# Up-projection phase: fixed homes for the raw pages, deeper prefetch and new job order in the side work that prepares the second token half, and a matching layout for the down phase

A Trainium2 kernel in Tile, reviewed for correctness before it was run.

## The reference

~~~python
import jax, jax.numpy as jnp
from jax import lax
import numpy as np
D_MODEL = 1024
BATCH = 1
SEQ = 2048
DEPTH = 1
GRID_W = 64
HEAD_DIM = 64
A_HEADS = D_MODEL // (2 * HEAD_DIM)
A_KV_HEADS = A_HEADS // 4
A_WINDOW = 128
A_BLOCK = 128
B_HEADS = D_MODEL // (2 * HEAD_DIM)
B_KH_MAX = 8
B_KW = 16
D_FF = 4 * D_MODEL
EPS = 1e-6
A_WIDTH = A_HEADS * HEAD_DIM
A_KV_WIDTH = A_KV_HEADS * HEAD_DIM
B_WIDTH = B_HEADS * HEAD_DIM
IN_WIDTH = A_WIDTH + 2 * A_KV_WIDTH + 3 * B_WIDTH + 2 * D_MODEL
kernel_name = "hybrid_window_gqa_natten_gated_encoder"
def rms_norm(x, g):
    xf = x.astype(jnp.float32)
    var = jnp.mean(xf * xf, axis=-1, keepdims=True)
    return (xf * lax.rsqrt(var + EPS)).astype(x.dtype) * g
def alibi_slopes(n):
    return 2.0 ** (-8.0 * jnp.arange(1, n + 1, dtype=jnp.float32) / n)
def windowed_gqa(q, k, v, sink):
    b, s, _, d = q.shape
    nb = s // A_BLOCK
    grp = A_HEADS // A_KV_HEADS
    qb = q.reshape(b, nb, A_BLOCK, A_KV_HEADS, grp, d)
    pad = ((0, 0), (A_BLOCK, A_BLOCK), (0, 0), (0, 0))
    kp = jnp.pad(k, pad)
    vp = jnp.pad(v, pad)
    slopes = alibi_slopes(A_HEADS).reshape(A_KV_HEADS, grp)
    sink_f = sink.astype(jnp.float32).reshape(A_KV_HEADS, grp)
    scale = d ** -0.5
    def block(i):
        qi = qb[:, i]
        ki = lax.dynamic_slice_in_dim(kp, i * A_BLOCK, 3 * A_BLOCK, axis=1)
        vi = lax.dynamic_slice_in_dim(vp, i * A_BLOCK, 3 * A_BLOCK, axis=1)
        q_pos = i * A_BLOCK + jnp.arange(A_BLOCK)
        k_pos = (i - 1) * A_BLOCK + jnp.arange(3 * A_BLOCK)
        dist = jnp.abs(q_pos[:, None] - k_pos[None, :])
        valid = (dist <= A_WINDOW) & (k_pos[None, :] >= 0) & (k_pos[None, :] < s)
        sc = jnp.einsum('bqkgd,bskd->bkgqs', qi, ki).astype(jnp.float32) * scale
        sc = sc - slopes[:, :, None, None] * dist.astype(jnp.float32)
        sc = jnp.where(valid, sc, -jnp.inf)
        sink_col = jnp.broadcast_to(sink_f[None, :, :, None, None], sc.shape[:-1] + (1,))
        p = jax.nn.softmax(jnp.concatenate([sc, sink_col], axis=-1), axis=-1)[..., :-1]
        return jnp.einsum('bkgqs,bskd->bqkgd', p.astype(v.dtype), vi)
    out = lax.map(block, jnp.arange(nb))
    return jnp.moveaxis(out, 0, 1).reshape(b, s, A_WIDTH)
def neighborhood_attn(q, k, v, rpb):
    b, s, h, d = q.shape
    rows = s // GRID_W
    kh = min(B_KH_MAX, rows)
    qg = q.reshape(b, rows, GRID_W, h, d)
    kg = k.reshape(b, rows, GRID_W, h, d)
    vg = v.reshape(b, rows, GRID_W, h, d)
    cols = jnp.arange(GRID_W)
    col_start = jnp.clip(cols - B_KW // 2, 0, GRID_W - B_KW)
    col_idx = col_start[:, None] + jnp.arange(B_KW)[None, :]
    dc = col_idx - cols[:, None] + (B_KW - 1)
    rpb_f = rpb.astype(jnp.float32)
    scale = d ** -0.5
    def row(r):
        r0 = jnp.clip(r - kh // 2, 0, rows - kh)
        kr = lax.dynamic_slice_in_dim(kg, r0, kh, axis=1)
        vr = lax.dynamic_slice_in_dim(vg, r0, kh, axis=1)
        kn = kr[:, :, col_idx]
        vn = vr[:, :, col_idx]
        qr = lax.dynamic_index_in_dim(qg, r, axis=1, keepdims=False)
        sc = jnp.einsum('bchd,brckhd->bhcrk', qr, kn).astype(jnp.float32) * scale
        dr = r0 + jnp.arange(kh) - r + (B_KH_MAX - 1)
        bias = rpb_f[:, dr[:, None, None], dc[None, :, :]]
        sc = sc + jnp.transpose(bias, (0, 2, 1, 3))[None]
        p = jax.nn.softmax(sc.reshape(b, h, GRID_W, kh * B_KW), axis=-1)
        p = p.reshape(b, h, GRID_W, kh, B_KW).astype(v.dtype)
        return jnp.einsum('bhcrk,brckhd->bchd', p, vn)
    out = lax.map(row, jnp.arange(rows))
    return jnp.moveaxis(out, 0, 1).reshape(b, s, B_WIDTH)
def setup_inputs(seed: int = 0) -> dict:
    key = jax.random.key(seed)
    ks = jax.random.split(key, 14)
    f32 = jnp.float32
    def nrm(k, shape, scale):
        return jax.random.normal(k, shape, f32) * scale
    return {
        "x": nrm(ks[0], (BATCH, SEQ, D_MODEL), 1.0),
        "norm_mix": 1.0 + nrm(ks[1], (DEPTH, D_MODEL), 0.02),
        "w_in": nrm(ks[2], (DEPTH, D_MODEL, IN_WIDTH), D_MODEL ** -0.5),
        "b_gate": nrm(ks[3], (DEPTH, 2 * D_MODEL), 0.01),
        "sink": nrm(ks[4], (DEPTH, A_HEADS), 0.5),
        "rpb": nrm(ks[5], (DEPTH, B_HEADS, 2 * B_KH_MAX - 1, 2 * B_KW - 1), 0.1),
        "w_proj_a": nrm(ks[6], (DEPTH, A_WIDTH, D_MODEL), A_WIDTH ** -0.5),
        "w_proj_b": nrm(ks[7], (DEPTH, B_WIDTH, D_MODEL), B_WIDTH ** -0.5),
        "w_out": nrm(ks[8], (DEPTH, D_MODEL, D_MODEL), D_MODEL ** -0.5),
        "norm_mlp": 1.0 + nrm(ks[9], (DEPTH, D_MODEL), 0.02),
        "w_up": nrm(ks[10], (DEPTH, D_MODEL, D_FF), D_MODEL ** -0.5),
        "w_down": nrm(ks[11], (DEPTH, D_FF, D_MODEL), D_FF ** -0.5),
        "norm_final": 1.0 + nrm(ks[12], (D_MODEL,), 0.02),
    }
def reference(x, norm_mix, w_in, b_gate, sink, rpb, w_proj_a, w_proj_b, w_out,
              norm_mlp, w_up, w_down, norm_final):
    b, s, _ = x.shape
    sizes = [A_WIDTH, A_KV_WIDTH, A_KV_WIDTH, B_WIDTH, B_WIDTH, B_WIDTH, D_MODEL, D_MODEL]
    offsets = [int(o) for o in np.cumsum(sizes)[:-1]]
    for l in range(DEPTH):
        h = rms_norm(x, norm_mix[l])
        z = h @ w_in[l]
        q_a, k_a, v_a, q_b, k_b, v_b, g_a, g_b = jnp.split(z, offsets, axis=-1)
        y_a = windowed_gqa(q_a.reshape(b, s, A_HEADS, HEAD_DIM),
                           k_a.reshape(b, s, A_KV_HEADS, HEAD_DIM),
                           v_a.reshape(b, s, A_KV_HEADS, HEAD_DIM), sink[l])
        y_b = neighborhood_attn(q_b.reshape(b, s, B_HEADS, HEAD_DIM),
                                k_b.reshape(b, s, B_HEADS, HEAD_DIM),
                                v_b.reshape(b, s, B_HEADS, HEAD_DIM), rpb[l])
        gates = jax.nn.sigmoid((jnp.concatenate([g_a, g_b], axis=-1) + b_gate[l])
                               .astype(jnp.float32)).astype(x.dtype)
        merged = (gates[..., :D_MODEL] * (y_a @ w_proj_a[l])
                  + gates[..., D_MODEL:] * (y_b @ w_proj_b[l]))
        x = x + merged @ w_out[l]
        h2 = rms_norm(x, norm_mlp[l])
        x = x + jnp.square(jax.nn.relu(h2 @ w_up[l])) @ w_down[l]
    return rms_norm(x, norm_final)
_drawn_inputs = setup_inputs
def setup_inputs(seed=0):
    import zlib
    import numpy as np
    out = dict(_drawn_inputs(seed))
    spreads = {}
    factors = {'norm_mix': 8.0,
     'b_gate': 39.19,
     'sink': 8.0,
     'rpb': 6.998,
     'norm_mlp': 9.203,
     'norm_final': 8.252}
    for name, (base, spread) in spreads.items():
        noise = np.random.default_rng([zlib.crc32(name.encode()), seed]).standard_normal(out[name].shape)
        drawn = base * np.exp(spread * noise) if base else spread * noise
        out[name] = __import__('jax').numpy.asarray(drawn.astype(out[name].dtype))
    for name, factor in factors.items():
        out[name] = (out[name] * factor).astype(out[name].dtype)
    return out
~~~

## The kernel before

This version passed the check below.

Parts that the change does not touch are left out, as marked.

~~~python
from contextlib import ExitStack, nullcontext
import concourse.bass as bass
import concourse.tile as tile
from concourse import mybir
from concourse.masks import make_identity
from concourse._compat import with_exitstack
F32 = mybir.dt.float32
F32R = mybir.dt.float32r
AF = mybir.ActivationFunctionType
ALU = mybir.AluOpType
PSUM = bass.MemoryType.PSUM
DRAM = bass.MemoryType.DRAM
D = 1024
S = 2048
HD = 64
AH = 8
BH = 8
FF = 4096
EPS = 1e-6
P = 128
KC = D // P
NB = 4
BT = 512
ROWS = 32
GW = 64
NEG = -1.0e30
O_QA, O_KA, O_VA, O_QB, O_KB, O_VB, O_GA, O_GB = 0, 512, 640, 768, 1280, 1792, 2304, 3328
B_R0 = [0, 4, 12, 20]
B_NR = [12, 16, 16, 12]
B_C0 = [0, 8, 24, 40]
B_W = [24, 32, 32, 24]
B_USE = [(0, 1), (0, 2), (0, 2), (1, 2), (1, 2), (2, 2), (2, 2), (3, 1)]
T_ROWS = 26
T_RO = 12
T_COFF = [8, 8, 8, 15]
T_W = [24, 32, 32, 24]
JT = [0, 1, 1, 2]
IT = [0, 1, 1, 2]
# ... lines 39 to 74 left out
def encoder_layer(ctx, tc, x, norm_mix, w_in, b_gate, sink, rpb, w_pa, w_pb, w_out,
                  norm_mlp, w_up, w_down, norm_final, dist_a, mask_b, out):
    nc = tc.nc
    V, A, G, PE, SY = nc.vector, nc.scalar, nc.gpsimd, nc.tensor, nc.sync
    def pool(name, side=None, space=None, stack=None):
        kw = {"reuse_waits": "tile"} if space is not DRAM else {}
        if side:
            kw["side"] = side
        if space:
            kw["space"] = space
        return (stack or ctx).enter_context(tc.tile_pool(name=name, bufs=1, **kw))
# ... lines 86 to 92 left out
    def psum(tag, bufs):
        n_ps[0] += 1
        return pps[tag].tile([P, 512], F32, tag=tag, bufs=bufs, name=f"{tag}_{n_ps[0]}")
    n_t = [0]
    def T(pl, shape, dt, tag, bufs):
        n_t[0] += 1
        pl = pl[tag] if isinstance(pl, dict) else pl
        return pl.tile(shape, dt, tag=tag, bufs=bufs, name=f"{tag}_{n_t[0]}")
    ident = cp.tile([P, P], F32, name="ident")
    make_identity(nc, ident)
    g_mix = cp.tile([P, KC], F32, name="g_mix")
    bg = cp.tile([P, 24], F32, name="bg")
    sink_t = cp.tile([P, AH], F32, name="sink_t")
    power = cr.tile([P, 1], F32, name="power")
    G.memset(power, -0.5)
    warm = cp.tile([P, 1], F32, name="warm")
# ... lines 109 to 115 left out
    qs_a = [[dp.tile([P, 4, 8, P], F32, name=f"qs_a{g}{m}") for m in range(2)] for g in range(2)]
    ks_a = [dp.tile([2, P, S // 2], F32, name=f"ks_a{m}") for m in range(2)]
    vs_a = [dp.tile([2, P, 8, P], F32, name=f"vs_a{m}") for m in range(2)]
    qs_b = [dp.tile([2, P, 4, 4, P], F32, name=f"qs_b{t}") for t in range(4)]
    ks_b = [dp.tile([2, P, S], F32, name=f"ks_b{t}") for t in range(4)]
    vs_b = [dp.tile([4 * GW, 4, 512], F32, name=f"vs_b{t}") for t in range(4)]
    h1d = [dp.tile([D, BT], F32, name=f"h1d{b}") for b in range(2)]
    zg = [[dp.tile([D, BT], F32, name=f"zg{b}{n}") for n in range(2)] for b in range(NB)]
    zp = [[dp.tile([P, BT], F32, name=f"zp{b}{f}") for f in range(8)] for b in range(NB)]
    h1s = {n: dp.tile([BT, BT], F32, name=f"h1sum{n}") for n in (5, 6, 7, 4)}
    y_a = [dp.tile([256, S], F32, name=f"y_a{g}") for g in range(2)]
    y_b = [dp.tile([P, S], F32, name=f"y_b{t}") for t in range(4)]
    x2d = [dp.tile([BT, D], F32, name=f"x2d{b}") for b in range(NB)]
    tabs = [dp.tile([BH, T_ROWS * w], F32, name=f"tab{n}") for n, w in enumerate((24, 32, 24))]
# ... lines 130 to 221 left out
    PAGE = [P, 4, BT]
# ... lines 223 to 230 left out
    def zbank(pl, bufs=1):
        n_ps[0] += 1
        return pl.tile([P, 512], F32, tag="b", bufs=bufs, name=f"zb_{n_ps[0]}")
# ... lines 234 to 265 left out
    ORDER = (1, 2, 5, 6, 7, 4, 3)
# ... lines 267 to 440 left out
    QUADS = [(O_KA, P), (O_QA, 256), (O_QB, 256), *gate_quads[:2], (O_KB, 256), (O_VB, 256), *gate_quads[2:]]
    SECOND = len(QUADS)
# ... lines 443 to 545 left out
    wo_d = {n: dp.tile([2, 2, P, 2, BT], F32, name=f"wo_d{n}") for n in range(1, 8)}
    def wo_parts(k, own):
        rows = [own(), own()]
        for p, r in enumerate(rows):
            SY.dma_start(r, w_out[0][(4 * p + k) * P : (4 * p + k + 1) * P, :])
        yield
        b11, b12, b21, b22 = (r[:, j * BT : (j + 1) * BT] for r in rows for j in range(2))
        t1, t3 = (t[:, j * BT : (j + 1) * BT] for t in (own(),) for j in range(2))
        def part(n, src):
            hi = in_c()
            A.copy(hi.bitcast(F32R), src)
            V.tensor_tensor(out=src.bitcast(F32R), in0=src, in1=hi, op=ALU.subtract)
            for z, t, queue in ((0, hi, A), (1, src, G)):
                queue.dma_start(wo_d[n][k // 2, k % 2][:, z], t)
        add(V, t1, b12, b11, ALU.subtract)
        yield
        add(V, t3, b22, b12, ALU.subtract)
        part(1, b11)
        yield
        add(V, b12, b22, t1, ALU.subtract)
        part(3, b22)
        yield
        add(V, b11, b21, b12, ALU.subtract)
        for n, src in ((2, b21), (5, t1), (7, t3), (6, b12), (4, b11)):
            part(n, src)
            yield
    def own():
        return T(xp, [P, D], F32, "xin", 3)
    def h1_sums(k):
        lo, hi = own(), own()
        for t, p in ((lo, 0), (hi, 1)):
            for j in range(2):
                SY.dma_start(t[:, j * BT : (j + 1) * BT], h1d[j][p * BT + k * P : p * BT + (k + 1) * P, :])
        b11, b12, b21, b22 = (t[:, j * BT : (j + 1) * BT] for t in (lo, hi) for j in range(2))
        for _ in range(3):
            yield
        with tc.issue_after(seeded[0]) if seeded[0] else nullcontext():
            for t, p in ((lo, 0), (hi, 1)):
                scaled(t, t, 4 * p + k)
        for n, out, x, y in ((5, b11, b12, b11), (7, b12, b22, b12), (6, b22, b22, b11), (4, b21, b21, b22)):
            yield
            add(V, out, x, y, ALU.subtract)
            G.dma_start(h1s[n][k * P : (k + 1) * P, :], out)
    def h1_page(n, src, p=None):
        pages = in_page[n](), in_page[n]()
        for half in range(2):
            t = own().rearrange("p (k c) -> p k c", k=2)
            SY.dma_start(t, src[half * 256 : (half + 1) * 256].rearrange("(k p) t -> p k t", p=P))
            h, l = (halves(page)[half] for page in pages)
            if p is None:
                split(t, h, l, V)
                continue
# ... lines 598 to 602 left out
    def h1_right(out):
        for n in ORDER_3:
            yield
            b, p = {1: (0, 0), 2: (0, 1), 3: (1, 1)}.get(n, (None, None))
            out[n] = h1_page(n, h1s[n]) if b is None else h1_page(n, h1d[b][p * BT : (p + 1) * BT], p)
    def h1_last(out):
        for _ in range(4):
            yield
        out["b12"] = h1_page(6, h1d[1][0:BT], 0)
    def in_turn(gens):
        for g in gens:
            yield from g
    right2, n_wo = {}, [0]
    prep = iter(())
    for q in range(2, len(QUADS)):
        if q != SECOND + 1:
            prep = iter(())
        steps, b0 = 1, 0
        if q == 5:
            prep = wo_parts(0, own)
        elif q in (6, 7):
            k = 2 * (q - 6)
            prep, steps = in_turn((h1_sums(k), h1_sums(k + 1))), 2
        elif q == SECOND - 1:
            prep = h1_right(right2)
        elif q == len(QUADS) - 1:
            prep = h1_last(right2)
        elif q >= SECOND and q != SECOND + 1:
            n_wo[0] += 1
            prep = wo_parts(n_wo[0], own)
        if q == SECOND:
            right, b0 = right2, 2
# ... lines 635 to 639 left out
        lf = list(in_left(ws, QUADS[q][1], (1, 2) if q == 2 else (), ORDER if q == 2 else ORDER_3))
        if q + 1 < len(QUADS):
            ws = in_weights(*QUADS[q + 1])
        if q in (3, 4):
            xt = x_tiles(xp, q - 1, 3)
        ops2.extend(lf if q == 2 else ())
        for n, _ in enumerate(quad2 if q == 2 else in_seeded(*QUADS[q], iter(lf), right, b0)):
            for _ in range(steps if q != SECOND or n % 2 else 0):
                next(prep, None)
            if q in (3, 4) and 1 <= n < 3:
# ... lines 650 to 656 left out
    hp = {2: [[right2[n][z] for n in (1, 2)] for z in range(2)],
          3: [[right2[n][z] for n in ("b12", 3)] for z in range(2)]}
    s_z.close()
    s_zp.close()
# ... lines 661 to 688 left out
    def attn_a(u, g, i):
        c0, c1 = (1 if i == 0 else 0), (2 if i == 15 else 3)
        lo, hi = c0 * P, c1 * P
        n = hi - lo
        if bias_a[g] is None:
            make_bias_a(g)
        base = (i - 1) * P
# ... lines 696 to 747 left out
    def behind(f=None):
        while lagged:
            lagged.pop(0)()
        if f:
            lagged.append(f)
    def chain(gens):
        for k, g in enumerate(gens):
            if k + 2 < len(gens):
                next(gens[k + 2])
            if 0 < k < len(gens) - 1:
                next(gens[k + 1])
            yield from g
    def drive(units, live, last, ahead=2):
        for u in units:
            next(u)
            live.append(u)
            if len(live) > ahead:
                next(live.pop(0), None)
        while last and live:
            next(live.pop(0), None)
        if last:
            behind()
    def paced(filler, given, total, span, lag, tail=0, last=False):
        while given[0] < total:
            at = given[0] * (span + lag) // (total - tail) - lag
            if at >= len(marks):
                if not last:
                    return
                at = len(marks) - 1
            now[0] = max(at, 0)
            with tc.issue_after(marks[at]) if at >= 0 else nullcontext():
# ... lines 779 to 787 left out
    def gate_tiles(*fs):
# ... lines 789 to 791 left out
        yield
        for b in (3, 2) if len(fs) > 1 else (2, 3):
            for f, hl in zip(fs, hls):
                ps = psum("mm", 1)
                yield from in_chunks(ps, hl, hp[b])
                if f not in zs:
                    zs[f] = T(wp, [P, 2, BT], F32, "z", 4)
                half_tanh(zs[f][:, b - 2], ps, f)
# ... lines 800 to 804 left out
    def y_pages(b0):
        at, n = now[0], 0
        for b in (b0, b0 + 1):
            ypages[b] = [in_page[(6, 3, 1, 2)[b]]() for _ in range(2)]
            for g in range(2):
                h, l = (halves(t)[g] for t in ypages[b])
                SY.dma_start(l.bitcast(F32), y_a[g][:, b * BT : (b + 1) * BT].rearrange("(c p) t -> p c t", p=P))
                with tc.issue_after(casts[min(at + 3 + n + n // 2, len(casts) - 1)]):
                    A.copy(h, l.bitcast(F32))
                    V.tensor_tensor(out=l, in0=l.bitcast(F32), in1=h.bitcast(F32), op=ALU.subtract)
                n += 1
    casts, now, v_loads, q_loads = [], [0], [], []
    def load_z(f, b, i, tied=True):
        z = T(wp, [P, 2, BT], F32, "z", 4)
        u = now[0] // 4 + 2
        with tc.issue_after(v_loads[u]) if tied and u < len(v_loads) else nullcontext():
            for j in range(2):
                SY.dma_start(z[:, j], zg[b + j][0][(f + i) * P : (f + i + 1) * P, :])
        return z
    def proj_tiles(f):
# ... lines 825 to 827 left out
        yield
        z_next = z_next or load_z(f, 0, 0)
        for b in (0, 2):
            for i in range(2):
# ... lines 832 to 911 left out
    def attn_b(n_u, h, j, k, bias):
# ... lines 913 to 948 left out
        def result(pair, kp, pieces, ph, pl):
# ... lines 950 to 952 left out
            for c, i0, ni, o in pieces:
                for z, src in enumerate((ph, pl)):
                    PE.matmul(po[0][:, i0 * P : (i0 + ni) * P], v[:kp, c, :],
                              src[:kp, o : o + ni * P], start=first[0], stop=(c == 7 and z == 1),
# ... lines 957 to 984 left out
    def all_b():
# ... lines 986 to 990 left out
        for h in range(BH):
            k = k_next
            for n, j in enumerate((0, 3, 1, 2) if h == 0 else range(4)):
                if j != 2:
                    if tables:
                        raws.append(load_raw(*tables.pop(0)))
                    bias = make_bias_b(raws.pop(0), JT[j])
                if n == (2 if h == 0 else 1) and h < BH - 1:
                    pieces = load_k(h + 1)
                if n > (h == 0) and h < BH - 1 or n == 0 and h == 1:
                    k_next = next(pieces)
                u = attn_b(4 * h + n, h, j, k, bias)
                next(u)
                yield u
    def ahead_of(units, n):
        ready = []
        for u in units:
            ready.append(u)
            if len(ready) > n:
                yield ready.pop(0)
        yield from ready
    units = ahead_of(all_b(), 1)
    drive((next(units) for _ in range(15)), live, False)
# ... lines 1014 to 1048 left out
    def bank_at(i):
        n_b[0] += 1
        return pms[i].tile([P, 512], F32, tag="b", bufs=1, name=f"b_{n_b[0]}")
    h2d = [dp.tile([D, BT], F32, name=f"h2d{b}") for b in range(NB)]
# ... lines 1053 to 1064 left out
    TWICE = (1, 2, 4)
    ats = [None] + [[dp.tile([P, 2, BT], F32, name=f"at{n}_{k}") for k in range(16 if n not in TWICE else 0)]
                    for n in range(1, 8)]
    at2 = {n: {p: [dp.tile([P, 2, BT], F32, name=f"at{n}_{p}_{k}") for k in range(4)] for p in ORDER_3}
           for n in TWICE}
    s_up = ExitStack()
    up_page, up_rings = {}, {}
    def in_rotation(rings):
        turn = [0]
        def tile(i=None):
            turn[0] += i is None
            return rings[(turn[0] - 1) % len(rings) if i is None else i]()
        return tile
    def up_homes(*tags):
        made = {}
        for t in tags:
            shape, dt, bufs = {"raw": (PAGE, F32, 5), "whla": ([P, 2, 4, 256], F32R, 1), "whlb": ([P, 2, 4, 256], F32R, 2),
                               "S": ([P, 4, 256], F32, 2), "rb": (PAGE, F32, 1), "chunk": ([P, 2, BT], F32, 2),
                               "c": ([P, BT], F32, 11)}.get(t, (PAGE, F32R, 2))
            if t == "raw":
                made[t] = in_rotation([ring(s_up, f"u{t}{i}", shape, dt, 1) for i in range(bufs)])
                continue
            made[t] = ring(s_up, f"u{t}", shape, dt, bufs)
            if t[:2] == "bh":
                up_page[int(t[2])] = made[t]
        up_rings.update(made)
    n_whl = [0]
    def up_whl():
        n_whl[0] += 1
        return (up_rings["whla"] if n_whl[0] % 3 == 1 else up_rings["whlb"])()
    def up_weights(q, behind=None, m=0):
        ws = []
        for p in range(2):
            w = up_rings["raw"](q % 2 * 2 + p if m else None)
            with tc.issue_after(behind) if behind else nullcontext():
                SY.dma_start(w, w_up[0][p * BT : (p + 1) * BT, q * BT : (q + 1) * BT].rearrange("(k p) f -> p k f", p=P))
            ws.append(w)
        return ws
    def up_left(ws, behind=None):
        out = {}
        for _ in up_left_steps(ws, out, behind):
            pass
        return out
    def up_left_steps(ws, out, behind=None, eng=V):
        a11, a21 = ws[0][:, :, 0:256], ws[0][:, :, 256:512]
        a12, a22 = ws[1][:, :, 0:256], ws[1][:, :, 256:512]
        def parts(src, eng):
            hl = up_whl()
            split(src, hl[:, 0], hl[:, 1], eng)
            return hl
        with tc.issue_after(behind) if behind else nullcontext():
            out[1] = parts(a11, V)
        yield
        s1 = up_rings["S"]()
        with tc.issue_after(behind) if behind else nullcontext():
            add(V, s1, a21, a22)
        out[5] = parts(s1, V)
        yield
        add(eng, a21, a11, a21, ALU.subtract)
        s2 = up_rings["S"]()
        add(eng, s2, a22, a21, ALU.subtract)
        out[6] = parts(s2, eng)
        yield
        out[2] = parts(a12, V)
        yield
        out[7] = parts(a21, V)
        yield
        out[4] = parts(a22, V)
        last_left[0] = rounded[0]
        yield
        add(V, a12, a12, s2, ALU.subtract)
        out[3] = parts(a12, V)
    h2s_d = {n: dp.tile([BT, BT], F32, name=f"h2sum{n}") for n in (5, 6, 7, 4)}
    h2p_d = {n: [dp.tile([BT, BT], F32, name=f"h2part{n}{z}") for z in range(2)] for n in (1, 5)}
    def by_gain(t, k):
        A.activation(t, t, AF.Copy, scale=g_mix[:, k : k + 1])
    def parts_ahead(n, k):
        src = h2d[2] if n == 1 else h2s_d[n]
        def load():
            t = up_rings["chunk"]()
            SY.dma_start(t[:, 0], src[k * P : (k + 1) * P, :])
            return t
        def work(t):
            lo, hi = t[:, 0], t[:, 1]
            yield
            yield
            if n == 1:
                by_gain(lo, k)
            A.copy(hi.bitcast(F32R), lo)
            V.tensor_tensor(out=lo.bitcast(F32R), in0=lo, in1=hi, op=ALU.subtract)
            for z, c in enumerate((hi, lo)):
                G.dma_start(h2p_d[n][z][k * P : (k + 1) * P, :], c)
        return load, work
    def ahead(k, own):
        def load():
            b = {}
            for p in range(2):
                t = own[:, p].rearrange("p (j c) -> p j c", j=2) if k % 2 == 0 else up_rings["chunk"]()
                b.update({(p, j): t[:, j] for j in range(2)})
            for j, p in ((0, 0), (1, 0), (1, 1), (0, 1)):
                SY.dma_start(b[p, j], h2d[2 + j][p * BT + k * P : p * BT + (k + 1) * P, :])
            return b
        def work(b):
            t1, t3, t2, t4 = b[0, 0], b[0, 1], b[1, 1], b[1, 0]
            for n, out, x, y in ((5, t1, t3, t1), (7, t3, t2, t3), (6, t2, t2, t1), (4, t4, t4, t2)):
                yield
                if n == 5:
                    for p, j in b:
                        by_gain(b[p, j], 4 * p + k)
                add(V, out, x, y, ALU.subtract)
                G.dma_start(h2s_d[n][k * P : (k + 1) * P, :], out)
        return load, work
    def turn(b, g, own):
        def load():
            t = up_rings["chunk"]().rearrange("p a c -> p (a c)").rearrange("p (t c) -> p t c", t=4)
            SY.dma_start(t, x2d[2 + b].rearrange("(t p) c -> p t c", p=P)[:, :, g * 256 : (g + 1) * 256])
            return t
        def work(part):
            yield
            yield
            for t in range(4):
                A.activation(part[:, t], part[:, t], AF.Copy, scale=late_rstd(b, t))
            turned_parts(h2d[2 + b], own, [part[:, t] for t in range(4)], g, G)
        return load, work
    def kept_ahead():
        own = up_rings["rb"]().rearrange("p (a k) c -> p a (k c)", a=2)
        jobs = [turn(b, g, own[:, b]) for g in (0, 2, 1, 3) for b in range(2)]
        jobs += [parts_ahead(1, k) for k in range(4)]
        jobs += [ahead(k, own) for k in range(4)]
        jobs += [parts_ahead(5, k) for k in range(4)]
        for _ in range(2):
            yield
        data = jobs[0][0]()
        for n, (load, work) in enumerate(jobs):
            if data is None:
                data = load()
                for _ in range(2):
                    yield
            steps = work(data)
            if 12 <= n < 16:
                for _ in range(2):
                    next(steps)
                    yield
            data = jobs[n + 1][0]() if n + 1 < len(jobs) and n != 15 else None
            yield from steps
    def late_rstd(b, t):
        n = 16 + 4 * b + t
        return bg[:, n : n + 1]
    page_done = [None]
    def up_right(m):
        right = {}
        def block(b, j, p):
            with tc.issue_after(wo_dma[0]) if not m else nullcontext():
                SY.dma_start(b, h2d[2 * m + j][p * BT : (p + 1) * BT, :].rearrange("(k p) t -> p k t", p=P))
            if m:
                for k in range(4):
                    by_gain(b[:, k], 4 * p + k)
            return b
        def parts(n, src, p=None):
            hi, lo = up_page[n](), up_page[n]()
            if p is None:
                for s, h, l in zip(halves(src), halves(hi), halves(lo)):
                    last = split(s, h, l, V)
            else:
                for k in range(4):
                    scaled(hi[:, k], src[:, k], 4 * p + k)
                    last = scaled_less(lo[:, k], src[:, k], 4 * p + k, hi[:, k].bitcast(F32))
            right[n] = (hi, lo)
            page_done[0] = last
        def gained(t, p):
            for k in range(4):
                by_gain(t[:, k], 4 * p + k)
        def gained_less(out, a, p, c):
            for k in range(4):
                scaled_less(out[:, k], a[:, k], 4 * p + k, c[:, k])
        def made(n, i):
            b = up_rings["raw"](i)
            SY.dma_start(b, h2s_d[n].rearrange("(k p) t -> p k t", p=P))
            return b
        def loaded(n):
            right[n] = up_page[n](), up_page[n]()
            for t, d in zip(right[n], h2p_d[n]):
                SY.dma_start(t.bitcast(F32), d.rearrange("(k p) t -> p k t", p=P))
        if m:
            yield
            loaded(1)
            loaded(5)
            parts(6, made(6, 2))
            yield right
            parts(2, block(up_rings["raw"](3), 0, 1))
            parts(7, made(7, 4))
            parts(4, made(4, 2))
            parts(3, block(up_rings["rb"](), 1, 1))
            return
        b11 = block(up_rings["raw"](), 0, 0)
        yield
        b12 = block(up_rings["raw"](), 1, 0)
        t = up_rings["raw"]()
        for o, x, y in zip(*map(halves, (t, b12, b11))):
            add(V, o, x, y, ALU.subtract)
        parts(1, b11, 0)
        parts(5, t, 0)
        yield
        with tc.issue_after(last_left[0]):
            gained(t, 0)
        yield
        with tc.issue_after(last_left[0]):
            gained(b12, 0)
        yield
        b22 = block(up_rings["raw"](), 1, 1)
        gained_less(t, b22, 1, t)
        parts(6, t)
        yield right
        b21 = block(up_rings["rb"](), 0, 1)
        parts(2, b21, 1)
        yield right
        gained_less(b12, b22, 1, b12)
        parts(7, b12)
        gained_less(b21, b21, 1, t)
        parts(4, b21)
        yield
        with tc.issue_after(last_square[0]):
            parts(3, b22, 1)
    def squared(c, src=None):
        if src is None:
            A.activation(c, c, AF.Relu)
        else:
            A.activation(by_token(c), by_place(src), AF.Relu)
        last_square[0] = A.activation(c, c, AF.Square).ins
    last_square = [None]
    def last_page(rights):
        for _ in range(2):
            yield
        next(rights, None)
    n_inner = [0]
    def up_quad(m, q, lf, right, spread, each, rest=()):
        x, y, z = [None] * 2, [None] * 2, [None] * 2
        c1, u2, c11, c22 = [None] * 2, [None] * 2, [None] * 2, [None] * 2
        def plus(out, ps, c):
            return add(V, by_token(out), by_place(ps), by_token(c))
        def keep(n, a, c):
            if n not in TWICE:
                G.dma_start(ats[n][2 * q + a][:, m], c)
                return
# ... lines 1309 to 1315 left out
            n_inner[0] += 1
            t = up_rings["raw"](4) if n_inner[0] % 2 else up_rings["rb"]()
            for i in range(2):
                (G if q == 7 else SY).dma_start(t[:, i], at2[n][1 + i][q // 2][:, q % 2])
# ... lines 1320 to 1331 left out
        def kept(ps):
            c = up_rings["c"]()
            return c, A.copy(by_token(c), by_place(ps)).ins
        def sums(a):
            a11, a12, a21, a22 = c11[a], c1[a], u2[a], c22[a]
            s1, s2, s4 = a22, a11, up_rings["c"]()
            if m or q == 7:
                two = up_rings["chunk"]()
                s1, s2 = two[:, 0], two[:, 1]
            add(V, s1, a21, a22)
# ... lines 1342 to 1349 left out
        for n in ORDER_3 if seeds else (1, 5, 6, 2, 7, 4, 3):
            hl, (rh, rl) = lf[n], right[n]
            last = None
            for a in range(2):
                if n == 1:
                    x[a] = bank()
                elif n == 5:
                    z[a] = bank()
                elif n == 6 and not seeds:
                    y[a] = bank()
                ps = {1: x, 2: x, 5: z, 3: z, 6: y, 7: y, 4: y}[n][a]
# ... lines 1361 to 1378 left out
                elif n == 4 and seeds:
                    c1[a] = up_rings["c"]()
                    squared(c1[a], ps)
                    keep(2, a, c1[a])
                    sums(a)
                elif n == 1:
                    c1[a] = up_rings["c"]()
                    copied = A.copy(by_token(c1[a]), by_place(ps)).ins
                elif n == 6:
                    u2[a] = up_rings["c"]()
                    last = plus(u2[a], ps, c1[a])
                elif n == 2:
                    c11[a] = up_rings["c"]()
                    squared(c11[a], ps)
                    keep(1, a, c11[a])
                elif n == 7:
                    c22[a] = up_rings["c"]()
                    plus(c22[a], ps, c1[a])
                    last = plus(c22[a], z[a], c22[a])
# ... lines 1398 to 1407 left out
                if n == 1 and a:
                    for _ in range(5 if rest else 0):
                        with tc.issue_after(copied):
                            next(rest, None)
                if last and (a or each):
                    with tc.issue_after(last):
                        next(spread, None)
    started = []
    def up_start():
# ... lines 1417 to 1423 left out
        rest = up_left_steps(ws, lf, eng=G)
        started.extend((rights, lf, rest))
        for _ in range(2):
            next(rest)
        yield
    ORDER_O = (1, 2, 5, 6, 3, 7, 4)
# ... lines 1430 to 1491 left out
    def beside_out(m):
        loads = load_y(1) if m == 0 else up_start()
        for n in range(7):
            if n < 2:
                with tc.issue_after(wo_dma[0]):
                    rows[1].extend(x_row(m, 1, 2 * n + t) for t in range(2))
            elif m == 0 and n in (3, 5):
                y_behind[0] = wo_dma[0]
# ... lines 1500 to 1513 left out
    for m in range(2):
# ... lines 1515 to 1554 left out
        def all_operands():
            yield from ready
            yield from operands
        beside = beside_out(m)
        out_products(m, all_operands(), rows, beside)
    for _ in beside:
        pass
    s_m.close()
    s_wo.close()
    up_homes("bh6", "c", "bh2", "rb", "bh7", "bh4", "chunk", "bh3")
    rights, lf, rest = started
    for _ in range(2):
        right = next(rights)
    for _ in rest:
        pass
    kept = kept_ahead()
    for m in range(2):
        if m:
            right = next(rights)
            lf = {}
            rest = up_left_steps(up_weights(0, None, m), lf)
            for _ in range(3):
                next(rest)
        next(rights, None)
        ws = None
        for q in range(8):
            lf = up_left(ws, page_done[0] if m == 0 and q == 1 else None) if q else lf
            if m == 0 and q == 6:
                rights = up_right(1)
                next(rights)
            spread = (kept if q else last_page(rights)) if m == 0 else iter(())
            next(spread, None)
            if q < 7:
                ws = up_weights(q + 1, last_dma[0] if m == 0 and q == 0 else None, m)
            up_quad(m, q, lf, right, spread, q > 0, rest if m == 1 and q == 0 else ())
    s_up.close()
    s_dn = ctx.enter_context(ExitStack())
    zws = [ring(s_dn, f"ZW{i}", [P, 4, BT], F32, 1) for i in range(3)]
    x2_ = ring(s_dn, "x2", [P, BT], F32, 8)
    dt = ring(s_dn, "dt", [P, BT], F32, 2)
    junk_ = ring(s_dn, "junk", [P, BT], F32, 2)
    p5_ = ring(s_dn, "p5", [P, BT], F32, 8)
    dah = ring(s_dn, "dah", [P, 2, 2, BT], F32R, 4)
    zws.append(ring(s_dn, "ZW3", [P, 4, BT], F32, 1))
    da = ring(s_dn, "da", [P, 2, BT], F32, 4)
    X2 = [r() for r in [ring(s_dn, "X", [P, 2, BT], F32, 4)] for _ in range(4)]
    st_ = ring(s_dn, "st", [P, 4], F32, 16)
    gf = ring(s_dn, "gf", [P, D], F32, 1)()
    ring(s_dn, "gap", [P, 384], F32, 1)()
    dwh = ring(s_dn, "dwh", [P, 2, BT], F32R, 4)
    t2_ = ring(s_dn, "t2", [P, 4, BT], F32, 4)
    dw = ring(s_dn, "dw", [P, BT], F32, 8)
    Y = [r() for r in [ring(s_dn, "Y", [P, BT], F32, 8)] for _ in range(8)]
    X, Z, W, Z2 = [x[:, i] for x in X2 for i in range(2)], [], [], []
    def left(n, k, part=None):
        raw, hl = da(), dah()
        use = slice(0, 2) if part is None else slice(part, part + 1)
        das.append(SY.dma_start(raw[:, use], ats[n][k][:, use]).ins)
        last_lo[0] = split(raw[:, use], hl[:, 0, use], hl[:, 1, use], V)
        return hl
    last_lo, das = [None], []
    def w_block(k, p, j):
        f = 4 * (k // 2) + 2 * p + k % 2
        w = dw()
        with tc.issue_after(das[-3]):
            SY.dma_start(w, w_down[0][f * P : (f + 1) * P, j * BT : (j + 1) * BT])
        return w
    t2, quarters = [None] * 16, []
    def make_t2(k):
        b11, b12, b22 = w_block(k, 0, 0), w_block(k, 0, 1), w_block(k, 1, 1)
        if k % 4 == 0:
            quarters.append(t2_())
        t2[k] = quarters[-1][:, k % 4]
        with tc.issue_after(last_lo[0]):
            add(V, b12, b22, b12, ALU.subtract)
        add(V, t2[k], b12, b11)
    def make_t4(k):
        w = w_block(k, 1, 0)
# ... lines 1633 to 1636 left out
    def twice_right(n):
        p, j = {1: (0, 0), 2: (1, 0)}[n]
        out = [zw() for zw in zws]
        def load():
            for a in range(2):
                for qq in range(4):
# ... lines 1643 to 1645 left out
                    yield
        return quartered(out), load()
    def wide(t):
        return t.rearrange("p (i c) -> p i c", i=2)
    def twice_sums(rs):
        for r in rs:
            b11, b12, b22 = r[:, :, 0, 0], r[:, :, 0, 1], r[:, :, 1, 1]
            t1, t2 = wide(p5_()), wide(p5_())
            with tc.issue_after(last_lo[0]):
                add(V, t1, b12, b11, ALU.subtract)
            add(V, t2, b22, t1, ALU.subtract)
            add(V, b12, b22, b12, ALU.subtract)
            yield t1, t2
    def twice(n, rs, loads, sums=None):
# ... lines 1660 to 1662 left out
        def right(p, k):
            b11, b12, b21, b22 = (rs[k][:, :, a, j] for a in range(2) for j in range(2))
            t1, t2 = sums[k] if sums else (b11, b11)
            src = {1: b11, 2: b21, 3: b22, 5: t1, 6: t2, 7: b12, 4: t2}[p]
            if p == 4:
                add(V, src, b21, t2, ALU.subtract)
            elif not sums and p in (5, 6, 7):
                add(V, src, *{5: (b12, b11), 6: (b22, b11), 7: (b22, b12)}[p], ALU.subtract)
            hl = dwh()
            hi, lo = (wide(hl[:, i]) for i in range(2))
# ... lines 1673 to 1730 left out
    def add_x2(c, i, j, t):
        r = row_of(i, t)
        xt = x2_()
        with tc.issue_after(das[-1]):
            SY.dma_start(xt, x2d[r // BT][r % BT : r % BT + P, j * BT : (j + 1) * BT])
        add(V, c, c, xt)
    sums = {}
    def squares(c, i, j, t):
        if (i, t) not in sums:
            sums[i, t] = st_()
        junk = junk_()
# ... lines 1742 to 1787 left out
    for n in (1, 6, 2, 7, 5, 3, 4):
        if n in TWICE:
            twice(n, *ready[n])
            if n == 2:
                later.extend((lambda t=t: early(X[t], 0, t)) for t in range(8))
            continue
        if n == 6:
            ready[2] = list(twice_right(2))
        elif n == 7:
            with tc.issue_after(das[-1]):
                SY.dma_start(gf, bcast(norm_final, D))
            A.activation(gf, gf, AF.Copy, scale=float(D) ** 0.5)
            Z2.extend(zw() for zw in zws[:2])
            Z.extend(r[:, i] for r in Z2 for i in range(4))
            W.extend(r[:, i] for r in [zw() for zw in zws[2:]] for i in range(4))
        elif n == 3:
            ready[4] = [quartered(quarters), iter(())]
        banks = [bank() for _ in range(8)]
        for k in range(16):
# ... lines 1807 to 1812 left out
            if n in (6, 3):
                twin = {6: 2, 3: 4}[n]
                if k == 6:
                    made = twice_sums(ready[twin][0])
                    ready[twin].append([])
                if k >= 8 and k % 2 == 0:
                    ready[twin][2].append(next(made))
            lf, rt = left(n, k), right_(n, k)
            for t in range(8):
# ... lines 1822 to 1830 left out
_INS = ["x", "norm_mix", "w_in", "b_gate", "sink", "rpb", "w_proj_a", "w_proj_b", "w_out",
        "norm_mlp", "w_up", "w_down", "norm_final"]
_OUTS = [((1, 2048, 1024), "float32")]
def kernel(**inputs):
    import numpy as _np
    import concourse.bacc as _bacc
    import concourse.tile as _tile
    from concourse import mybir as _mybir
    from concourse.bass_utils import run_bass_kernel_spmd as _run
    nc = _bacc.Bacc("TRN2", target_bir_lowering=False, num_devices=1, dynamic_dma_scratch_size=1024)
    arrays, args = {}, []
    named = [(n, _np.ascontiguousarray(inputs[n])) for n in _INS]
    named += list(zip(("dist_a", "mask_b"), host_constants()))
    for name, a in named:
        arrays[f"in_{name}_dram"] = a
        args.append(nc.dram_tensor(f"in_{name}_dram", a.shape, _mybir.dt.from_np(a.dtype), kind="ExternalInput").ap())
    for i, (shape, dtype) in enumerate(_OUTS):
        dt = _mybir.dt.from_np(_np.dtype(dtype))
        args.append(nc.dram_tensor(f"out_{i}_dram", shape, dt, kind="ExternalOutput").ap())
    with _tile.TileContext(nc, schedule_with_timeline_sim=True) as tc:
        encoder_layer(tc, *args)
    r = _run(nc, [arrays], core_ids=[0])
    got = tuple(r.results[0][f"out_{i}_dram"] for i in range(len(_OUTS)))
    return got[0]
~~~

## The change

The five raw pages of the up-projection get fixed homes instead of a rotation: weights alternate between pages 0 and 3 and pages 2 and 1, which leaves page 4 free. The side work for the second token half borrows page 4 as two extra chunk buffers, so its loads can run two jobs ahead of the work. Splitting of the product-5 operand is interleaved with the sums that produce it instead of waiting for all four. The down phase places its ZW and x2 pools so that they inherit the raw pages in the order in which those fall free.

~~~diff
--- before.py
+++ after.py
@@ -1094,9 +1094,9 @@
         return (up_rings["whla"] if n_whl[0] % 3 == 1 else up_rings["whlb"])()
     def up_weights(q, behind=None, m=0):
         ws = []
         for p in range(2):
-            w = up_rings["raw"](q % 2 * 2 + p if m else None)
+            w = up_rings["raw"]((2 - p if q % 2 else 3 * p) if m or q else 3 + p)
             with tc.issue_after(behind) if behind else nullcontext():
                 SY.dma_start(w, w_up[0][p * BT : (p + 1) * BT, q * BT : (q + 1) * BT].rearrange("(k p) f -> p k f", p=P))
             ws.append(w)
         return ws
@@ -1140,9 +1140,9 @@
         A.activation(t, t, AF.Copy, scale=g_mix[:, k : k + 1])
     def parts_ahead(n, k):
         src = h2d[2] if n == 1 else h2s_d[n]
         def load():
-            t = up_rings["chunk"]()
+            t = spare()
             SY.dma_start(t[:, 0], src[k * P : (k + 1) * P, :])
             return t
         def work(t):
             lo, hi = t[:, 0], t[:, 1]
@@ -1158,9 +1158,9 @@
     def ahead(k, own):
         def load():
             b = {}
             for p in range(2):
-                t = own[:, p].rearrange("p (j c) -> p j c", j=2) if k % 2 == 0 else up_rings["chunk"]()
+                t = own[:, p].rearrange("p (j c) -> p j c", j=2) if k % 2 == 0 else spare()
                 b.update({(p, j): t[:, j] for j in range(2)})
             for j, p in ((0, 0), (1, 0), (1, 1), (0, 1)):
                 SY.dma_start(b[p, j], h2d[2 + j][p * BT + k * P : p * BT + (k + 1) * P, :])
             return b
@@ -1175,9 +1175,9 @@
                 G.dma_start(h2s_d[n][k * P : (k + 1) * P, :], out)
         return load, work
     def turn(b, g, own):
         def load():
-            t = up_rings["chunk"]().rearrange("p a c -> p (a c)").rearrange("p (t c) -> p t c", t=4)
+            t = spare().rearrange("p a c -> p (a c)").rearrange("p (t c) -> p t c", t=4)
             SY.dma_start(t, x2d[2 + b].rearrange("(t p) c -> p t c", p=P)[:, :, g * 256 : (g + 1) * 256])
             return t
         def work(part):
             yield
@@ -1185,29 +1185,34 @@
             for t in range(4):
                 A.activation(part[:, t], part[:, t], AF.Copy, scale=late_rstd(b, t))
             turned_parts(h2d[2 + b], own, [part[:, t] for t in range(4)], g, G)
         return load, work
+    spares, n_spare = [], [0]
+    def spare():
+        if not spares:
+            t = up_rings["raw"](4)
+            spares.extend((t[:, 0:2], t[:, 2:4]))
+        n_spare[0] += 1
+        return spares[n_spare[0] // 2 % 2] if n_spare[0] % 2 else up_rings["chunk"]()
     def kept_ahead():
         own = up_rings["rb"]().rearrange("p (a k) c -> p a (k c)", a=2)
         jobs = [turn(b, g, own[:, b]) for g in (0, 2, 1, 3) for b in range(2)]
         jobs += [parts_ahead(1, k) for k in range(4)]
-        jobs += [ahead(k, own) for k in range(4)]
-        jobs += [parts_ahead(5, k) for k in range(4)]
+        for k in range(4):
+            jobs.append(ahead(k, own))
+            if k:
+                jobs.append(parts_ahead(5, k - 1))
+        jobs.append(parts_ahead(5, 3))
         for _ in range(2):
             yield
-        data = jobs[0][0]()
-        for n, (load, work) in enumerate(jobs):
-            if data is None:
-                data = load()
+        data = []
+        for n, (_, work) in enumerate(jobs):
+            while len(data) < min(n + 3, len(jobs)) and (len(data) < 19 or n == 18):
+                data.append(jobs[len(data)][0]())
+            if n == 19:
                 for _ in range(2):
                     yield
-            steps = work(data)
-            if 12 <= n < 16:
-                for _ in range(2):
-                    next(steps)
-                    yield
-            data = jobs[n + 1][0]() if n + 1 < len(jobs) and n != 15 else None
-            yield from steps
+            yield from work(data[n])
     def late_rstd(b, t):
         n = 16 + 4 * b + t
         return bg[:, n : n + 1]
     page_done = [None]
@@ -1248,19 +1253,19 @@
         if m:
             yield
             loaded(1)
             loaded(5)
-            parts(6, made(6, 2))
+            parts(6, made(6, 4))
             yield right
-            parts(2, block(up_rings["raw"](3), 0, 1))
+            parts(2, block(up_rings["raw"](2), 0, 1))
             parts(7, made(7, 4))
-            parts(4, made(4, 2))
+            parts(4, made(4, 1))
             parts(3, block(up_rings["rb"](), 1, 1))
             return
-        b11 = block(up_rings["raw"](), 0, 0)
-        yield
-        b12 = block(up_rings["raw"](), 1, 0)
-        t = up_rings["raw"]()
+        b11 = block(up_rings["raw"](0), 0, 0)
+        yield
+        b12 = block(up_rings["raw"](1), 1, 0)
+        t = up_rings["raw"](2)
         for o, x, y in zip(*map(halves, (t, b12, b11))):
             add(V, o, x, y, ALU.subtract)
         parts(1, b11, 0)
         parts(5, t, 0)
@@ -1270,9 +1275,9 @@
         yield
         with tc.issue_after(last_left[0]):
             gained(b12, 0)
         yield
-        b22 = block(up_rings["raw"](), 1, 1)
+        b22 = block(up_rings["raw"](0), 1, 1)
         gained_less(t, b22, 1, t)
         parts(6, t)
         yield right
         b21 = block(up_rings["rb"](), 0, 1)
@@ -1588,10 +1593,13 @@
                 ws = up_weights(q + 1, last_dma[0] if m == 0 and q == 0 else None, m)
             up_quad(m, q, lf, right, spread, q > 0, rest if m == 1 and q == 0 else ())
     s_up.close()
     s_dn = ctx.enter_context(ExitStack())
-    zws = [ring(s_dn, f"ZW{i}", [P, 4, BT], F32, 1) for i in range(3)]
-    x2_ = ring(s_dn, "x2", [P, BT], F32, 8)
+    zws, x2s = [None] * 3, [None] * 2
+    for homes, i in ((zws, 0), (x2s, 0), (zws, 2), (zws, 1), (x2s, 1)):
+        homes[i] = (ring(s_dn, f"ZW{i}", [P, 4, BT], F32, 1) if homes is zws else
+                    ring(s_dn, f"x2{i}", [P, BT], F32, 4))
+    x2_ = in_rotation(x2s)
     dt = ring(s_dn, "dt", [P, BT], F32, 2)
     junk_ = ring(s_dn, "junk", [P, BT], F32, 2)
     p5_ = ring(s_dn, "p5", [P, BT], F32, 8)
     dah = ring(s_dn, "dah", [P, 2, 2, BT], F32R, 4)
~~~

## The check

The check is the build for the chip, then a run in the instruction-level simulator with its race detector on. The run must end, and the outputs must be finite and agree with the reference within bounds. The ways it can end:

A. it passes
B. a data race: two accesses to the same memory (SBUF, PSUM or DRAM) that nothing orders, a PSUM bank conflict among them
C. a semaphore race: a wait that different increments can meet, or an increment or clear that is not ordered with a wait and can change what the wait sees
D. deadlock or hang: instructions wait on each other for ever, whether the build finds the cycle, the simulator stops, or the run times out
E. NaN or inf turns up in an output or on the way
F. wrong values: finite, but they differ from the reference by more than the check allows
G. a read of memory that was never written or still holds another tile's data, or an access out of bounds
H. the build refuses the kernel: no space, an operand or instruction that the hardware rules do not allow, or a check of the builder such as low-precision accumulation
I. the chip stops the program with an error

## The review, before the run

**Raw pages, first half.** `up_right(0)` takes page 0 for `b11`, 1 for `b12`, 2 for `t`, and page 0 again for `b22`, after `parts(1, b11, 0)`. Weights q=0 take pages 3 and 4. Weights q=1 take 2 and 1. By then the bare `next(rights, None)` has traced the last uses of `t` and `b12`. Weights q=2 take 0 and 3, after `parts(3, b22, 1)` inside quad 0. Safe.

**Page 4.** `spare()` takes it once, after the `rest` loop has consumed the q=0 weights. The next owner is `made(6, 4)` at m=1, then `made(7, 4)` and the `keep` temporaries. The omitted lines of `keep` appear to reach the temporaries only at m=1, where both halves of a level-two block exist. Both spare halves belong to one tile, so their reuse is ordinary tracked WAR. Safe.

**Raw pages, second half.** Weights q=0 use 0 and 3. `block(up_rings["raw"](2), 0, 1)` and `made(4, 1)` use the pages of q=7 of the first half, already split. Weights q=1 take 2 and 1 after both are traced. Safe.

**Buffers of the side jobs.** Odd spares alternate between the page halves and even ones use the two-slot `chunk` ring. Three jobs are in flight over four buffers. Job 13 takes spares 13 and 14, job 14 takes 15, job 16 takes 16, job 17 takes 17 and 18. Each chunk's predecessor two places back is finished when it is requested. `own` is reloaded for `ahead(2)` at n=13, after job 12. Safe.

**Yield count.** Old: 2+16+8+16+2+8 = 52. New: 2+16+8+16+8+2 = 52. The side work ends at the same step as before.

**Order of DRAM writes and reads.** The new list is: 0–7 `turn`, 8–11 `parts_ahead(1, k)`, 12 `ahead(0)`, 13 `ahead(1)`, 14 `parts_ahead(5, 0)`, 15 `ahead(2)`, 16 `parts_ahead(5, 1)`, 17 `ahead(3)`, 18 `parts_ahead(5, 2)`, 19 `parts_ahead(5, 3)`.

The loop `while len(data) < min(n + 3, len(jobs))` issues the load of job n+2 before the work of job n. A job's load therefore sees only the writes of jobs up to its index minus 3.

- Jobs 8–11 read `h2d[2]`. Rows for k=2 come from job 4 and are loaded at n=8. Safe.
- Jobs 12, 13, 15 and 17 read `h2d` after all turns. Safe.
- Job 16 is loaded at n=14, after job 13. Safe.
- Job 18 is loaded at n=16, after job 15. Safe.
- Job 19 needs job 17. The guard `(len(data) < 19 or n == 18)` holds it back. Safe.
- **Job 14 needs job 12.** At n=12 `len(data)` is 14, 14 < 15 holds, and the guard does not cover it. The line `SY.dma_start(t[:, 0], src[k * P : (k + 1) * P, :])` is issued with `src = h2s_d[5]`, k=0. Only afterwards does `yield from work(data[12])` trace `G.dma_start(h2s_d[n][k * P : (k + 1) * P, :], out)`, the first write to that tile anywhere.

Tile follows the traced order, so this pair becomes a read followed by a write (WAR), not a RAW. No wait can make the load see the sum. The old code loaded the first `parts_ahead(5, ...)` only after all four `ahead` jobs, through `n != 15`.

Rows 0–127 of `h2s_d[5]` are read while never written. If the run went on, NaN would be copied and split into `h2p_d[5]`, fetched by `loaded(5)`, and reach product 5 of the second half. The read of unwritten memory comes first. Since the order is tracked, this is not a race. The remaining doubt is whether the tool names the read, or the NaN it brings.

**Down layout.** Three 8 KiB ZW pools and two x2 pools of four 2 KiB slots total the same bytes as before. `in_rotation(x2s)` keeps eight slots in FIFO order. Safe.

**Numerics.** No arithmetic is altered apart from the stale operand.

Least trust: the prefetch bound in `kept_ahead` at n=12.

A 4%, B 4%, C 1%, D 5%, E 23%, F 5%, G 50%, H 7%, I 1%

Forecast: G

## The result

The version produced NaN or inf.

~~~text
NonfiniteError: h2sum5_11607 has 65536 nan elements, 100%
~~~

## The repair

A later version passed the same check. Against the failing version:

~~~diff
--- before.py
+++ after.py
@@ -1135,88 +1135,83 @@
         add(V, a12, a12, s2, ALU.subtract)
         out[3] = parts(a12, V)
     h2s_d = {n: dp.tile([BT, BT], F32, name=f"h2sum{n}") for n in (5, 6, 7, 4)}
     h2p_d = {n: [dp.tile([BT, BT], F32, name=f"h2part{n}{z}") for z in range(2)] for n in (1, 5)}
     def by_gain(t, k):
         A.activation(t, t, AF.Copy, scale=g_mix[:, k : k + 1])
     def parts_ahead(n, k):
         src = h2d[2] if n == 1 else h2s_d[n]
         def load():
-            t = spare()
+            t = spare(k % 2 if n == 1 else k > 1, k // 2 if n == 1 else k)
             SY.dma_start(t[:, 0], src[k * P : (k + 1) * P, :])
             return t
         def work(t):
             lo, hi = t[:, 0], t[:, 1]
             yield
             yield
             if n == 1:
                 by_gain(lo, k)
             A.copy(hi.bitcast(F32R), lo)
             V.tensor_tensor(out=lo.bitcast(F32R), in0=lo, in1=hi, op=ALU.subtract)
             for z, c in enumerate((hi, lo)):
                 G.dma_start(h2p_d[n][z][k * P : (k + 1) * P, :], c)
         return load, work
     def ahead(k, own):
         def load():
             b = {}
             for p in range(2):
-                t = own[:, p].rearrange("p (j c) -> p j c", j=2) if k % 2 == 0 else spare()
+                t = own[:, p].rearrange("p (j c) -> p j c", j=2) if k in (0, 3) else spare(k == 2, p)
                 b.update({(p, j): t[:, j] for j in range(2)})
             for j, p in ((0, 0), (1, 0), (1, 1), (0, 1)):
                 SY.dma_start(b[p, j], h2d[2 + j][p * BT + k * P : p * BT + (k + 1) * P, :])
             return b
         def work(b):
             t1, t3, t2, t4 = b[0, 0], b[0, 1], b[1, 1], b[1, 0]
             for n, out, x, y in ((5, t1, t3, t1), (7, t3, t2, t3), (6, t2, t2, t1), (4, t4, t4, t2)):
                 yield
                 if n == 5:
                     for p, j in b:
                         by_gain(b[p, j], 4 * p + k)
                 add(V, out, x, y, ALU.subtract)
                 G.dma_start(h2s_d[n][k * P : (k + 1) * P, :], out)
         return load, work
     def turn(b, g, own):
         def load():
-            t = spare().rearrange("p a c -> p (a c)").rearrange("p (t c) -> p t c", t=4)
+            t = spare(b, (0, 2, 1, 3).index(g)).rearrange("p a c -> p (a c)").rearrange("p (t c) -> p t c", t=4)
             SY.dma_start(t, x2d[2 + b].rearrange("(t p) c -> p t c", p=P)[:, :, g * 256 : (g + 1) * 256])
             return t
         def work(part):
             yield
             yield
             for t in range(4):
                 A.activation(part[:, t], part[:, t], AF.Copy, scale=late_rstd(b, t))
             turned_parts(h2d[2 + b], own, [part[:, t] for t in range(4)], g, G)
         return load, work
-    spares, n_spare = [], [0]
-    def spare():
+    spares = []
+    def spare(raw, i):
+        if not raw:
+            return up_rings["chunk"]()
         if not spares:
             t = up_rings["raw"](4)
             spares.extend((t[:, 0:2], t[:, 2:4]))
-        n_spare[0] += 1
-        return spares[n_spare[0] // 2 % 2] if n_spare[0] % 2 else up_rings["chunk"]()
+        return spares[i % 2]
     def kept_ahead():
         own = up_rings["rb"]().rearrange("p (a k) c -> p a (k c)", a=2)
         jobs = [turn(b, g, own[:, b]) for g in (0, 2, 1, 3) for b in range(2)]
         jobs += [parts_ahead(1, k) for k in range(4)]
-        for k in range(4):
-            jobs.append(ahead(k, own))
-            if k:
-                jobs.append(parts_ahead(5, k - 1))
-        jobs.append(parts_ahead(5, 3))
+        jobs += [ahead(k, own) for k in range(4)]
+        jobs += [parts_ahead(5, k) for k in range(4)]
         for _ in range(2):
             yield
         data = []
         for n, (_, work) in enumerate(jobs):
-            while len(data) < min(n + 3, len(jobs)) and (len(data) < 19 or n == 18):
+            while len(data) < min(n + 3, len(jobs)):
                 data.append(jobs[len(data)][0]())
-            if n == 19:
-                for _ in range(2):
-                    yield
             yield from work(data[n])
     def late_rstd(b, t):
         n = 16 + 4 * b + t
         return bg[:, n : n + 1]
     page_done = [None]
     def up_right(m):
         right = {}
         def block(b, j, p):
             with tc.issue_after(wo_dma[0]) if not m else nullcontext():
~~~

## Which parts matter

Each of these was run through the same check:

- only the part of the repair at lines 1194 to 1195 (from `n_spare[0] += 1`) of the failing version: produced NaN or inf, as before
- only the part of the repair at lines 1200 to 1213 (from `for k in range(4):`) of the failing version: gave wrong values ("output 0 (1, 2048, 1024): relative error 9.195e-01 (under 2e-2 is asked for); farthest at (0, 1552, 944): -36.17802047729492 for 18.021791458129883")
- the repair without its part at lines 1200 to 1213 (from `for k in range(4):`) of the failing version: produced NaN or inf, as before

## Why

**The fault.** The new job list in `kept_ahead` interleaves `parts_ahead(5, k - 1)` with the `ahead` jobs. Numbered from zero, the turns are jobs 0–7, the product-1 parts 8–11, `ahead(0)` 12, `ahead(1)` 13 and `parts_ahead(5, 0)` 14.

The loop `while len(data) < min(n + 3, len(jobs)) and (len(data) < 19 or n == 18):` calls the load of job n+2 before the work of job n. At n=12 `data` holds 14 entries, 14 < 15 holds, and the guard only holds back job 19. So job 14 loads at that point:

- First `SY.dma_start(t[:, 0], src[k * P : (k + 1) * P, :])`, with `src` as `h2s_d[5]` and k=0.
- Then `yield from work(data[n])` runs `ahead(0)`, whose `G.dma_start(h2s_d[n][k * P : (k + 1) * P, :], out)` is the first write of those rows.

Tile orders accesses as they are traced. It therefore makes the write wait for the read, and no wait can bring the sum to the load. The rows have never been written, and the simulator holds NaN there. One such load covers 128 × 512 = 65536 elements. That is the count in the message, all of them NaN, and `h2sum5` is the name given to this tile. The version before loaded its first product-5 part only after all four `ahead` jobs, through `n != 15`.

**The repair.** The part at 1200–1213 removes the NaN: without it the NaN stays, and with it alone the NaN is gone. It puts all `ahead` jobs at 12–15 and the parts at 16–19. Job 16+k now loads at n=14+k, after the work of job 12+k, so each read follows its write by one full job. That cures the cause. The special guard and the two extra yields are no longer needed.

That part alone gave wrong values. Following the traced order by hand shows a second conflict that it creates. In the failing version `ahead(2)` still takes `own`, through `k % 2 == 0`. In the new list it is job 14 and loads at n=12, before the work of `ahead(0)`, which sits in the same bytes of `own`. `ahead(0)` then works on the rows of k=2, scaled with the gain of k=0, and `ahead(2)` finds them already changed in place. The farthest error is at token 1552, in the second token half, where these sums are used.

Of the `ahead` jobs, the repair's `if k in (0, 3)` lets only jobs 12 and 15 use `own`. Job 15 loads at n=13, after job 12. `ahead(1)` and `ahead(2)` move to the chunk slots and the two halves of raw page 4.

**What is not at fault.** The edits of `spare` do not touch the NaN: the part at 1194–1195 alone left it. By count, the old alternation together with `k in (0, 3)` would also keep all buffers apart (not run). The raw-page homes in `up_weights` and `up_right` and the pool layout of the down phase are the same in the version that passed.

**Not settled.** No run tests `k in (0, 3)` by itself, so the `own` conflict as the cause of the wrong values rests on counting. It is not shown which call-site edits went with the part at 1194–1195. Nor is the trace position of `h2sum5_11607` shown.

## On a chip

Yes, it would do harm: the traced order makes the load run before the sum is stored, so product 5 of the second token half would be built partly from whatever that DRAM held, with no ordering violated that could raise an error. This rests on the code and the traced order; what bytes would be there on a chip is not shown.

## The review in hindsight

The review found the fault and gave the wrong letter. The deciding step was its rule that a load "sees only the writes of jobs up to its index minus 3". It checked this against every producing and consuming pair in the new list and got "Job 14 needs job 12". It also saw that the traced order turns the pair into a read followed by a write, and so ruled out a race.

It then wrote "The read of unwritten memory comes first" and forecast G at 50% against 23% for E. That assumed the tool refuses such a read. The simulator fills memory that was never written with NaN. `h2s_d[5]` is a DRAM tile of its own, made by `dp.tile`, and its rows had no earlier write. Such a read therefore surfaces as a non-finite value. The review named that doubt itself but settled it the wrong way.

Its closings on the raw pages, the down layout and the numerics agree with the repair, which leaves these as they were. Its counts of the side buffers and of the yields were made for the failing list; the repair changes both (its yields come to 50), so no run tests them.

## What to carry to other kernels

When a list of jobs with prefetch is reordered or its depth raised, list for each job what its load reads and which job's work writes it. Where the load of job n+d is traced before the work of job n, the producer must stand at least d+1 places earlier in the list, unless a guard holds that load back, as the one for job 19 did here. Do the same count for buffers that jobs share inside one tile: the reorder alone cured the NaN here but gave wrong values, and the count shows two jobs sharing `own` only two places apart. A traced-order framework orders what it was given, so a read traced before its write stays too early.
